# A change to a kernel

A Trainium2 kernel in raw Bass. Each change is traced through the code before it is run; then its result is given, and at the end why.

## The inputs

From the reference program:

~~~python
D_MODEL = 2048
BATCH = 1
SEQ = 256
DEPTH = 2
N_A_LAYERS = DEPTH // 2
N_B_LAYERS = DEPTH - N_A_LAYERS
RWKV_HEAD = 64
RWKV_HEADS = D_MODEL // RWKV_HEAD
D_DECAY_LORA = max(32, int(round(1.8 * D_MODEL ** 0.5 / 32)) * 32)
D_AAA_LORA = max(32, int(round(1.8 * D_MODEL ** 0.5 / 32)) * 32)
D_GATE_LORA = max(32, int(round(0.6 * D_MODEL ** 0.8 / 32)) * 32)
GN_EPS = 64e-5
MOBA_HEAD_DIM = 128
MOBA_HEADS = D_MODEL // MOBA_HEAD_DIM
MOBA_BLOCK = 256
MOBA_TOPK = 3
MOBA_Q_CHUNK = 32
NEG = -1e30
D_FF = ((8 * D_MODEL // 3 + 255) // 256) * 256
ALPHA = (2 * DEPTH) ** 0.25
BETA = (8 * DEPTH) ** -0.25
LN_EPS = 1e-5
kernel_name = "yoco_rwkv7_moba_deepnorm"
_drawn_inputs = setup_inputs
def setup_inputs(seed: int = 0) -> dict:
    key = jax.random.key(seed)
    ks = iter(jax.random.split(key, 40))
    f32 = jnp.float32
    D, F, H, N = D_MODEL, D_FF, RWKV_HEADS, RWKV_HEAD
    A, Bn = N_A_LAYERS, N_B_LAYERS
    HD = MOBA_HEADS * MOBA_HEAD_DIM
    def dense(shape, fan_in, scale=1.0):
        return jax.random.normal(next(ks), shape, f32) * (scale * fan_in ** -0.5)
    def noise(shape, s):
        return jax.random.normal(next(ks), shape, f32) * s
    ratio = jnp.arange(D, dtype=f32) / (D - 1)
    w0_base = -6.0 + 5.0 * ratio ** 0.85 + 0.5
    return {
        "x": jax.random.normal(next(ks), (BATCH, SEQ, D), f32),
        "a_mix": jax.random.uniform(next(ks), (A, 6, D), f32, 0.1, 0.9),
        "a_w_r": dense((A, D, D), D),
        "a_w_k": dense((A, D, D), D),
        "a_w_v": dense((A, D, D), D),
        "a_w_o": dense((A, D, D), D, BETA),
        "a_w0": w0_base[None, :] + noise((A, D), 0.1),
        "a_w1": dense((A, D, D_DECAY_LORA), D, 0.1),
        "a_w2": dense((A, D_DECAY_LORA, D), D_DECAY_LORA, 0.1),
        "a_a0": noise((A, D), 0.1),
        "a_a1": dense((A, D, D_AAA_LORA), D, 0.1),
        "a_a2": dense((A, D_AAA_LORA, D), D_AAA_LORA, 0.1),
        "a_g1": dense((A, D, D_GATE_LORA), D),
        "a_g2": dense((A, D_GATE_LORA, D), D_GATE_LORA),
        "a_k_k": 0.85 + noise((A, D), 0.02),
        "a_k_a": 1.0 + noise((A, D), 0.02),
        "a_r_k": -0.04 + noise((A, H, N), 0.02),
        "a_lnx_w": 1.0 + noise((A, D), 0.02),
        "a_lnx_b": noise((A, D), 0.02),
        "kv_w_k": dense((D, HD), D),
        "kv_w_v": dense((D, HD), D),
        "b_w_q": dense((Bn, D, HD), D),
        "b_w_o": dense((Bn, HD, D), HD, BETA),
        "ffn_w_gate": dense((DEPTH, D, F), D),
        "ffn_w_up": dense((DEPTH, D, F), D),
        "ffn_w_down": dense((DEPTH, F, D), F, BETA),
        "ln1_w": 1.0 + noise((DEPTH, D), 0.02),
        "ln1_b": noise((DEPTH, D), 0.02),
        "ln2_w": 1.0 + noise((DEPTH, D), 0.02),
        "ln2_b": noise((DEPTH, D), 0.02),
    }
def setup_inputs(seed=0):
    import zlib
    import numpy as np
    out = dict(_drawn_inputs(seed))
    spreads = {}
    factors = {'a_w1': 8.0,
     'a_w2': 8.0,
     'a_a0': 5.771,
     'a_a1': 8.0,
     'a_a2': 8.0,
     'a_k_k': 8.0,
     'a_k_a': 8.0,
     'a_r_k': 7.811,
     'a_lnx_w': 8.0,
     'a_lnx_b': 8.0}
    for name, (base, spread) in spreads.items():
        noise = np.random.default_rng([zlib.crc32(name.encode()), seed]).standard_normal(out[name].shape)
        drawn = base * np.exp(spread * noise) if base else spread * noise
        out[name] = __import__('jax').numpy.asarray(drawn.astype(out[name].dtype))
    for name, factor in factors.items():
        out[name] = (out[name] * factor).astype(out[name].dtype)
    return out
~~~

## The kernel

This version passes the check below. Parts that the changes do not touch are left out, as marked.

~~~python
from contextlib import ExitStack
import numpy as np
import concourse.bass as bass
from concourse import mybir
F32 = mybir.dt.float32
F32R = mybir.dt.float32r
ALU = mybir.AluOpType
ACT = mybir.ActivationFunctionType
AX = mybir.AxisListType
P = 128
D = 2048
T = 256
TT = T // P
KT = D // P
NB = 512
NJ = D // NB
FF = 5632
FT = FF // P
FB = FF // NB
KC = 2
RING = 4
CJ = KT // KC
CF = FT // KC
LR = 96
LG = 256
HD = 64
CHUNK = 64
PAIRS = D // P
LEVELS = 6
HEADS = 16
DEPTH = 2
ALPHA = float((2 * DEPTH) ** 0.25)
LN_EPS = 1e-5
GN_EPS = 64e-5
NEG = -1e30
SCALE = float(P) ** -0.5
DECAY = float(np.exp(-0.5))
C_ID, C_TI, C_TE, C_IND, C_AR, C_LM, C_BD, C_CAP = np.cumsum(
    [0, P, P, P, 2, 2 * P, LEVELS * P, P]).tolist()
C_END = C_CAP + 3 * P
# ... lines 41 to 61 left out
PH = {}
# ... lines 63 to 66 left out
    PH[_name] = (_c, _j)
    _c += _jobs * _per
    _j += _jobs
CHUNKS = _c
class Count:
    def __init__(self, sem):
        self.sem, self.base, self.n = sem, 0, 0
    def up(self, ins):
        ins.then_inc(self.sem, 1)
        self.n += 1
    def now(self, back=0):
        return self.base + (self.n - back)
    def enter(self, i, per):
        self.start, self.per = self.n, per
        self.base = i * per + self.start
        self.n = 0
    def leave(self, trips):
        assert self.n == self.per, (self.n, self.per)
        self.base, self.n = 0, self.start + trips * self.per
def trunk(nc, x, rows, rwkv_rows, lora, w, consts, ln_rows, y):
    with ExitStack() as ctx:
        def sem(name):
            return ctx.enter_context(nc.semaphore(name))
        def sb(name, shape, dt=F32, stack=ctx):
            return stack.enter_context(nc.sbuf_tensor(name, shape, dt))
        raw = sb("raw", [P, RING, KC, NB])
        whi = sb("whi", [P, RING, KC, NB], F32R)
        wlo = sb("wlo", [P, RING, KC, NB], F32R)
        ident = sb("ident", [P, P])
# ... lines 96 to 98 left out
        mv = sb("mv", [P, TT, 2])
        var = sb("var", [P, TT])
        rstd = sb("rstd", [P, TT])
# ... lines 102 to 107 left out
        ahi = sb("ahi", [P, KT, T], F32R)
        alo = sb("alo", [P, KT, T], F32R)
# ... lines 110 to 114 left out
        ps = ctx.enter_context(nc.psum_tensor("ps", [P, 8, NB], F32))
        def carve(base, at, *shape):
            n = int(np.prod(shape))
            v = base[:, at:at + n]
            if len(shape) == 1:
                return v
            names = "abcd"[:len(shape)]
            return v.rearrange(f"p ({' '.join(names)}) -> p {' '.join(names)}", **{q: n for q, n in zip(names[:-1], shape[:-1])})
        KB = 256
        K_ = carve(big, 0, TT, D)
        L_ = carve(big, 16 * KB, TT, D)
# ... lines 126 to 129 left out
        R_ = carve(big, 40 * KB, TT, D)
        V_ = carve(big, 56 * KB, TT, D)
        A_ = carve(big, 72 * KB, TT, D)
# ... lines 133 to 144 left out
        def tmp(*shape):
            n = int(np.prod(shape))
            place = next(p for p in places if p[1] + n <= p[2])
            place[1] += n
            return carve(place[0], place[1] - n, *shape)
        tri_i, tri_e, ind = tmp(P), tmp(P), tmp(2)
        mask_ar, mask_lv, mask_bd = tmp(2 * P), tmp(LEVELS, P), tmp(P)
        class Lane:
            def __init__(self, n):
# ... lines 154 to 160 left out
                PP = tmp(3, TT, P)
# ... lines 162 to 173 left out
        KN_ = carve(big, 88 * KB, TT, D)
# ... lines 175 to 177 left out
        H = carve(common, 0, TT, D)
        Zn = carve(common, 16 * KB, TT, D)
        ltmp = carve(common, 32 * KB, 2, KC, T)
        gtmp = carve(common, 32 * KB, TT, NB)
        wb = carve(big, 40 * KB, 2, D)
        Kn = carve(big, 40 * KB, TT, D)
        Vn = carve(big, 56 * KB, TT, D)
        Qn = carve(big, 72 * KB, TT, D)
        stg = [carve(big, (88 + 6 * n) * KB, 3, TT, 2 * P) for n in range(2)]
        QKT = [carve(big, (100 + 4 * n) * KB, 2, 4 * P) for n in range(2)]
        Sm = [carve(big, (108 + 3 * n) * KB, 2, 3 * P) for n in range(2)]
        PT = [carve(big, (114 + 3 * n) * KB, 2, 3 * P) for n in range(2)]
# ... lines 190 to 192 left out
        hi_done, split_done, chunk_used = sem("hi_done"), sem("split_done"), sem("chunk_used")
        bank_free = [sem("bank_free0"), sem("bank_free1")]
# ... lines 195 to 199 left out
        mix_done, mixhi_done, act_ready = sem("mix_done"), sem("mixhi_done"), sem("act_ready")
        dve_step, act_step = sem("dve_step"), sem("act_step")
        masks_in, g2_in, h0_in, wb_in, cap_in = (sem(n) for n in ("masks_in", "g2_in", "h0_in", "wb_in", "cap_in"))
# ... lines 203 to 208 left out
        gate_made, gated = sem("gate_made"), sem("gated")
        z_tr, z_tr_done = sem("z_tr"), sem("z_tr_done")
        xhat_done, ln_tr, ln_aff, ln_hi, h_done = (sem(n) for n in ("xhat_done", "ln_tr", "ln_aff", "ln_hi", "h_done"))
# ... lines 212 to 214 left out
        y_out = sem("y_out")
        block = ctx.enter_context(nc.Block())
        @block.sync
        def _(sp):
            def chunk(c, s, src):
                if not isinstance(c, int) or c >= RING:
                    sp.wait_ge(split_done, c - (RING - 1))
                sp.dma_start(raw[:, s], src.rearrange("(k p) n -> p k n", p=P)).then_inc(raw_landed[s], 16)
            def stream(c0, mats, kt, col):
                for n, m in enumerate(mats):
                    for j in range(kt // KC):
                        c = n * (kt // KC) + j
                        chunk(c0 + c, c % RING, m[j * KC * P:(j + 1) * KC * P, col])
            def blocks(c0, mats, kt, n):
                per = len(mats) * kt // KC
                if per % RING:
                    with sp.Fori(0, n // 2) as i:
                        for b in range(2):
                            for j in range(kt // KC):
                                c = b * (kt // KC) + j
                                chunk(i * (2 * per) + (c0 + c), c % RING,
                                      mats[0][j * KC * P:(j + 1) * KC * P, bass.ds(i * (2 * NB) + b * NB, NB)])
                else:
                    with sp.Fori(0, n) as i:
                        stream(i * per + c0, mats, kt, bass.ds(i * NB, NB))
            stream(0, [w["k"]], KT, slice(0, NB))
            for b in range(1, NJ):
                stream(b * CJ, [w["k"]], KT, slice(b * NB, (b + 1) * NB))
            blocks(PH["proj"][0] + NJ * CJ, [w["r"]], KT, NJ)
            blocks(PH["proj"][0] + 2 * NJ * CJ, [w["v"]], KT, NJ)
            blocks(PH["wo"][0], [w["o"]], KT, NJ)
            blocks(PH["up0"][0], [w["gate"][0], w["up"][0]], KT, FB)
            blocks(PH["down0"][0], [w["down"][0]], FT, NJ)
            for n, m in enumerate(("kv_k", "kv_v", "q")):
                blocks(PH["kvq"][0] + n * NJ * CJ, [w[m]], KT, NJ)
            blocks(PH["ao"][0], [w["ao"]], KT, NJ)
            blocks(PH["up1"][0], [w["gate"][1], w["up"][1]], KT, FB)
            blocks(PH["down1"][0], [w["down"][1]], FT, NJ)
            yv = y[0].rearrange("(t p) d -> p t d", p=P)
            for t in range(TT):
                sp.wait_ge(h_done, 3 * TT + t + 1)
                sp.dma_start(yv[:, t], H[:, t]).then_inc(y_out, 16)
            sp.wait_ge(y_out, 16 * TT)
        @block.gpsimd
        def _(pool):
            xv = x[0].rearrange("(t p) d -> p t d", p=P)
            nc.gpsimd.memset(idle[:], 0.0).then_inc(idle_set, 1)
            pool.wait_ge(idle_set, 1)
            def wait_aside(k, ready, value):
                pool.wait_ge(ready, value)
                nc.gpsimd.tensor_tensor(idle[:, k:k + 1], idle[:, 0:1], idle[:, 0:1], ALU.mult)
            nc.gpsimd.dma_start(ident[:], consts[:, C_ID:C_ID + P]).then_inc(id_in, 16)
            nc.gpsimd.dma_start(xn, xv).then_inc(x_in, 16)
            nc.gpsimd.dma_start(rowsn[0:6 * KT], rows).then_inc(rows_in, 16)
# ... lines 269 to 273 left out
            for dst, m, bias in ((w2, "w2", "w0"), (a2, "a2", "a0")):
                nc.gpsimd.dma_start(dst[0:LR], lora[m]).then_inc(wa2_in, 16)
                nc.gpsimd.dma_start(dst[LR:LR + 1], lora[bias]).then_inc(wa2_in, 16)
            pool.wait_ge(mix_done, 3 * (KT // KC))
            for n in range(NJ):
# ... lines 279 to 283 left out
            def load_par(cs):
                nc.gpsimd.dma_start(par, rwkv_rows[3:5, cs].partition_broadcast(P)).then_inc(par_in, 16)
# ... lines 286 to 291 left out
                def then(k, ins):
                    pstep.up(ins)
                    wait_aside(k, pool_step, pstep.now())
# ... lines 295 to 304 left out
            def mask_products(i):
                for ln, q in zip(lanes, lq):
                    pool.wait_ge(q["g_raw"], i + 1)
                    for n, x in ((1, 0), (1, 1), (0, 1)):
                        m = ln.G[:, n, x]
                        last = nc.gpsimd.tensor_tensor(m, m, mask_ar[:, x * P:(x + 1) * P].unsqueeze(1).broadcast_to([P, 4, P]), ALU.mult)
                    last.then_inc(q["g_set"], 1)
# ... lines 312 to 325 left out
            def load_wb(n, ready, value):
                pool.wait_ge(ready, value)
                nc.gpsimd.dma_start(wb, lnw(n)).then_inc(wb_in, 16)
# ... lines 329 to 331 left out
            def stage(i, s, which):
                cs = bass.ds(i * (4 * P) + 2 * s * P, 2 * P)
                if which == "qk":
                    nc.gpsimd.tensor_copy(stg[s][:, 0], Qn[:, :, cs])
                    nc.gpsimd.tensor_copy(stg[s][:, 1], Kn[:, :, cs]).then_inc(al[s]["qk_staged"], 1)
                else:
                    nc.gpsimd.tensor_copy(stg[s][:, 2], Vn[:, :, cs]).then_inc(al[s]["v_staged"], 1)
            for b in range(2):
                pool.wait_ge(bank_free[b], PH["ao"][1] // 2 + 1)
            for which in ("qk", "v"):
                for s in range(2):
# ... lines 343 to 347 left out
                        stage(i + 1, s, which)
            load_wb(2, al[1]["v_staged"], HEADS // 4)
            load_wb(3, chunk_used, CHUNKS)
        @block.tensor
        def _(pe):
            mm, tr = nc.tensor.matmul, nc.tensor.transpose
            def job(c, u, parity, kt, hi, lo):
                pe.wait_ge(bank_free[parity], u + 1)
                for ch in range(kt // KC):
                    s = (ch + (CF * parity if kt == FT else 0)) % RING
                    pe.wait_ge(split_done, c + (ch + 1))
                    for k2 in range(KC):
                        k = ch * KC + k2
                        for t in range(TT):
                            o, tok = ps[:, 2 * parity + t, :], slice(t * P, (t + 1) * P)
                            mm(o, hi[:, k, tok], whi[:, s, k2, :], start=(k == 0), stop=False)
                            mm(o, hi[:, k, tok], wlo[:, s, k2, :], start=False, stop=False)
                            last = mm(o, lo[:, k, tok], whi[:, s, k2, :], start=False, stop=(k == kt - 1))
                    last.then_inc(chunk_used, 1)
            def jobs(c0, j0, n, kt, hi, lo):
                per = kt // KC
                with pe.Fori(0, n // 2) as i:
                    for b in range(2):
                        job(i * (2 * per) + (c0 + b * per), i + j0 // 2, b, kt, hi, lo)
            pe.wait_ge(id_in, 16)
# ... lines 373 to 381 left out
            pe.wait_ge(rows_in, 32)
            tr(ps[:, 0, 0:6 * KT], rowsn[0:6 * KT], ident[0:6 * KT, 0:6 * KT]).then_inc(rows_made, 1)
            tr(ps[:, 2, 0:P], rowsl, ident[:]).then_inc(rows_made, 1)
            pe.wait_ge(xt_copied, KT // KC)
            pe.wait_ge(wa1_in, 32)
# ... lines 387 to 405 left out
                h, m = ((hw, w2), (ha, a2))[n // NJ]
                for t in range(TT):
                    last = mm(ps[:, 4 + 2 * (n % 2) + t, :], h[0:LR + 1, t * P:(t + 1) * P],
                              m[0:LR + 1, (n % NJ) * NB:(n % NJ + 1) * NB], start=True, stop=True)
                last.then_inc(lora2_made, 1)
            for n in range(3):
                pe.wait_ge(act_ready, (n + 1) * KT // KC)
                jobs(n * NJ * CJ, n * NJ, NJ, KT, ahi, alo)
            for b in range(2):
                pe.wait_ge(bank_free[b], 7)
            def rows_of(c):
                return c // 2, slice((c % 2) * CHUNK, (c % 2 + 1) * CHUNK)
            def blocks(out, lhs, rhs, **kw):
                for j in range(4):
                    last = mm(out(j), lhs(j), rhs(j), start=True, stop=True)
                return last
            def recur(i):
                one = i + 1
                both = [(lanes[s], lq[s], lanes[s].bank) for s in range(2)]
                def v_of(m):
                    return lambda j: m[:, j % 2, (j // 2) * HD:(j // 2 + 1) * HD]
# ... lines 427 to 479 left out
                def y_part(ln, b, n, rhs, j, **kw):
                    t, hh = j % 2, slice((j // 2) * HD, (j // 2 + 1) * HD)
                    return mm(ps[:, b + 3, t * P + hh.start:t * P + hh.stop], ln.G[:, n, 1, j, :], rhs[:, t, hh], skip_group_check=True, **kw)
# ... lines 483 to 485 left out
                for c in range(4):
# ... lines 487 to 500 left out
                    for ln, q, b in both:
# ... lines 502 to 504 left out
                        if c < 3:
                            mm(ps[:, b + 2, 0:P], ln.bh[rc, t, :], ln.U[rc, t, :], start=False, stop=True).then_inc(q["ps_made"], 1)
                    if c % 2:
                        for ln, q, b in both:
# ... lines 509 to 518 left out
            for n in range(NJ):
                if n >= 2:
                    pe.wait_ge(gated, n - 1)
                for t in range(TT):
                    for k in range(2):
                        last = mm(ps[:, 4 + 2 * (n % 2) + t, :], hg[:, k, t * P:(t + 1) * P], g2[:, k, n * NB:(n + 1) * NB], start=(k == 0), stop=(k == 1))
                last.then_inc(gate_made, 1)
            def transpose_act(src, made, made0, done, done0, first_wait):
                first_wait()
                for g in range(KT // KC):
                    if g >= 4:
                        pe.wait_ge(done, done0 + g - 3)
                    for k2 in range(KC):
                        for t in range(TT):
                            k = g * KC + k2
                            last = tr(ps[:, 4 + g % 4, k2 * T + t * P:k2 * T + (t + 1) * P], src[:, t, k * P:(k + 1) * P], ident[:])
                    last.then_inc(made, 1)
            transpose_act(R_, z_tr, 0, z_tr_done, 0, lambda: pe.wait_ge(gated, NJ))
            pe.wait_ge(z_tr_done, KT // KC)
            jobs(*PH["wo"], NJ, KT, ahi, alo)
            def norm_transposes(n):
                transpose_act(Zn, ln_tr, 0, ln_hi, n * KT // KC, lambda: pe.wait_ge(xhat_done, (n + 1) * TT))
                pe.wait_ge(ln_hi, (n + 1) * KT // KC)
            def ffn(layer):
                c0, j0 = PH[f"up{layer}"]
                u0 = layer * FB
                def h_transposes(i):
                    pe.wait_ge(bank_free[1], i + (j0 // 2 + 2 - u0))
                    for f in range(4):
                        for t in range(TT):
                            last = tr(ps[:, 4 + f // 2, (f % 2) * T + t * P:(f % 2) * T + (t + 1) * P], gtmp[:, t, f * P:(f + 1) * P], ident[:])
                    last.then_inc(h_tr, 1)
                job(c0, j0 // 2, 0, KT, ahi, alo)
                job(c0 + CJ, j0 // 2, 1, KT, ahi, alo)
                with pe.Fori(0, FB - 1) as i:
                    job(i * (2 * CJ) + (c0 + 2 * CJ), i + (j0 // 2 + 1), 0, KT, ahi, alo)
                    h_transposes(i + u0)
                    job(i * (2 * CJ) + (c0 + 3 * CJ), i + (j0 // 2 + 1), 1, KT, ahi, alo)
                    pe.wait_ge(hlo_done, i + (u0 + 1))
                h_transposes(u0 + FB - 1)
                pe.wait_ge(hlo_done, u0 + FB)
                jobs(*PH[f"down{layer}"], NJ, FT, hThi, hTlo)
            norm_transposes(0)
            ffn(0)
            norm_transposes(1)
            jobs(*PH["kvq"], 12, KT, ahi, alo)
            for b in range(2):
                pe.wait_ge(bank_free[b], PH["ao"][1] // 2 + 1)
            pe.wait_ge(cap_in, 16)
            with pe.Fori(0, HEADS // 4) as i:
                one = i + 1
                lane = [(al[s], 4 * s, stg[s], QKT[s], Sm[s], PT[s]) for s in range(2)]
# ... lines 571 to 593 left out
                        mm(ps[:, b + 2 + h, 0:T], v[:, 0], pt[:, h, 0:2 * P], start=True, stop=False, skip_group_check=True)
                        last = mm(ps[:, b + 2 + h, P:T], v[:, 1], pt[:, h, 2 * P:3 * P], start=False, stop=True, skip_group_check=True)
                    last.then_inc(q["o_made"], 1)
            for q in al:
                pe.wait_ge(q["olo_set"], HEADS // 4)
            jobs(*PH["ao"], NJ, KT, ahi, alo)
            norm_transposes(2)
            ffn(1)
        @block.scalar
        def _(act):
            A = nc.scalar.activation
            def split_hi(c, u, n):
                for ch in range(n):
                    s = ch % RING
                    act.wait_ge(raw_landed[s], (u + ch // RING + 1) * 16)
                    if not isinstance(c, int) or c + ch >= RING:
                        act.wait_ge(chunk_used, c + (ch - RING + 1))
                    nc.scalar.copy(whi[:, s], raw[:, s]).then_inc(hi_done, 1)
            for g in range(KT // KC):
                act.wait_ge(xt_made, g + 1)
                nc.scalar.copy(xT[:, g * KC:(g + 1) * KC, 1:T + 1], ps[:, 4 + g % 4, :].rearrange("p (k t) -> p k t", k=KC)).then_inc(xt_copied, 1)
            act.wait_ge(rows_made, 2)
            nc.scalar.copy(mixT[:], ps[:, 0, 0:6 * KT]).then_inc(bank_free[0], 1)
            nc.scalar.copy(lnT[:], ps[:, 2, 0:P]).then_inc(bank_free[1], 1)
            split_hi(0, 0, RING)
            act.wait_ge(lora1_made, 1)
            A(hw[0:LR], ps[0:LR, 4, 0:T], ACT.Tanh).then_inc(lora1_copied, 1)
            act.wait_ge(lora1_made, 2)
            nc.scalar.copy(ha[0:LR], ps[0:LR, 5, 0:T]).then_inc(lora1_copied, 1)
            act.wait_ge(lora1_made, 3)
            for m in range(2):
                A(hg[:, m], ps[:, 6 + m, 0:T], ACT.Sigmoid).then_inc(lora1_copied, 1)
            for n in range(2 * NJ):
                act.wait_ge(lora2_made, n + 1)
                dst = (L_, A_)[n // NJ][:, :, (n % NJ) * NB:(n % NJ + 1) * NB]
                A(dst, ps[:, 4 + 2 * (n % 2):6 + 2 * (n % 2), :], ACT.Sigmoid).then_inc(lora2_copied, 1)
            def project(c0, n, dst):
                with act.Fori(0, n // 2) as i:
                    for b in range(2):
                        split_hi(i * (2 * CJ) + (c0 + b * CJ + RING), i * (2 * CJ // RING) + (c0 + b * CJ + RING) // RING, CJ)
                        act.wait_ge(chunk_used, i * (2 * CJ) + (c0 + (b + 1) * CJ))
                        nc.scalar.copy(dst[:, :, bass.ds(i * (2 * NB) + b * NB, NB)], ps[:, 2 * b:2 * b + 2, :]).then_inc(bank_free[b], 1)
            def project_v(c0):
                for b in range(NJ):
                    c = c0 + b * CJ + RING
                    split_hi(c, c // RING, RING)
                    act.wait_ge(sq_asked, b + 1)
                    A(ntmp, KN_[:, :, b * NB:(b + 1) * NB], ACT.Square).then_inc(sq_done, 1)
                    split_hi(c + RING, c // RING + 1, RING)
                    act.wait_ge(chunk_used, c0 + (b + 1) * CJ)
                    nc.scalar.copy(V_[:, :, b * NB:(b + 1) * NB], ps[:, 2 * (b % 2):2 * (b % 2) + 2, :]).then_inc(bank_free[b % 2], 1)
            for n, dst in enumerate((K_, R_, V_)):
                for g in range(KT // KC):
                    act.wait_ge(mix_done, n * (KT // KC) + g + 1)
                    nc.scalar.copy(ahi[:, g * KC:(g + 1) * KC], mtmp[:, g % 2]).then_inc(mixhi_done, 1)
                if n < 2:
                    project(n * NJ * CJ, NJ, dst)
                else:
                    project_v(n * NJ * CJ)
            act.wait_ge(bank_free[0], 7)
            act.wait_ge(bank_free[1], 7)
            act.wait_ge(nk_done, NJ)
            def recur(i):
# ... lines 657 to 703 left out
            def quiet_jobs(c0, n, kt, last=False):
                per = kt // KC
                rounds = n // 2 - (1 if last else 0)
                if rounds:
                    with act.Fori(0, rounds) as i:
                        split_hi(i * (2 * per) + (c0 + RING), i * (2 * per // RING) + (c0 + RING) // RING, 2 * per)
                if last:
                    c = c0 + rounds * 2 * per + RING
                    split_hi(c, c // RING, 2 * per - RING)
            def norm_affine(n):
                for g in range(KT // KC):
                    act.wait_ge(ln_tr, n * (KT // KC) + g + 1)
                    if g >= 2 or n:
                        act.wait_ge(ln_hi, n * (KT // KC) + g - 1)
                    for k2 in range(KC):
                        k = g * KC + k2
                        ins = A(ltmp[:, g % 2, k2], ps[:, 4 + g % 4, k2 * T:(k2 + 1) * T], ACT.Identity,
                                scale=lnT[:, (n * 2) * KT + k:(n * 2) * KT + k + 1],
                                bias=lnT[:, (n * 2 + 1) * KT + k:(n * 2 + 1) * KT + k + 1])
                    ins.then_inc(ln_aff, 1)
            def ffn(layer):
                c0, _ = PH[f"up{layer}"]
                u0 = layer * FB
                def hidden_hi(i, f0):
                    act.wait_ge(h_tr, i + 1)
                    A(hThi[:, f0, :], ps[:, 4:6, :].rearrange("p a (k t) -> p (a k) t", k=2), ACT.Copy).then_inc(hhi_done, 1)
                split_hi(c0 + RING, c0 // RING + 1, CJ)
                act.wait_ge(chunk_used, c0 + CJ)
                A(gtmp, ps[:, 0:2, :], ACT.Silu).then_inc(bank_free[0], 1)
                split_hi(c0 + RING + CJ, c0 // RING + 1 + CJ // RING, CJ)
                act.wait_ge(h_done, (1 if layer == 0 else 3) * TT)
                with act.Fori(0, FB - 1) as i:
                    c = i * (2 * CJ) + (c0 + 2 * CJ)
                    u = i * (2 * CJ // RING) + (c0 + 2 * CJ) // RING
                    split_hi(c + RING, u + 1, CJ)
                    act.wait_ge(h_tr, i + (u0 + 1))
                    act.wait_ge(chunk_used, c + CJ)
                    A(gtmp, ps[:, 0:2, :], ACT.Silu).then_inc(bank_free[0], 1)
                    hidden_hi(i + u0, bass.ds(i * 4, 4))
                    split_hi(c + (RING + CJ), u + (1 + CJ // RING), CJ)
                hidden_hi(u0 + FB - 1, slice((FB - 1) * 4, FB * 4))
                quiet_jobs(PH[f"down{layer}"][0], NJ, FT, last=(layer == 1))
            quiet_jobs(PH["wo"][0], NJ, KT)
            norm_affine(0)
            ffn(0)
            norm_affine(1)
            act.wait_ge(h_done, 2 * TT)
            for n, dst in enumerate((Kn, Vn, Qn)):
                project(PH["kvq"][0] + n * NJ * CJ, NJ, dst)
            act.wait_ge(bank_free[0], PH["ao"][1] // 2 + 1)
            act.wait_ge(bank_free[1], PH["ao"][1] // 2 + 1)
            with act.Fori(0, HEADS // 4) as i:
                one = i + 1
                for s, q in enumerate(al):
                    act.wait_ge(q["nm_set"], one)
# ... lines 759 to 764 left out
                for s, q in enumerate(al):
                    act.wait_ge(q["pt_made"], one)
                    nc.scalar.copy(PT[s], ps[:, 4 * s:4 * s + 2, 0:3 * P]).then_inc(q["pt_set"], 1)
                for s, q in enumerate(al):
                    act.wait_ge(q["o_made"], one)
                    A(ahi[:, bass.ds(i * 4 + 2 * s, 2), :], ps[:, 4 * s + 2:4 * s + 4, 0:T], ACT.Copy).then_inc(q["ohi_set"], 1)
            quiet_jobs(PH["ao"][0], NJ, KT)
            norm_affine(2)
            ffn(1)
        @block.vector
        def _(dve):
            V = nc.vector
            step = Count(dve_step)
            def then(ins):
                step.up(ins)
                dve.wait_ge(dve_step, step.now())
            def rsqrt_seed(dst, src, t):
                I32 = mybir.dt.int32
                then(V.tensor_scalar(t.bitcast(I32), src.bitcast(I32), 1, None, ALU.logical_shift_right))
                then(V.tensor_scalar(dst.bitcast(I32), t.bitcast(I32), -1.0, float(0x5F3759DF), ALU.mult, ALU.add))
            def newton(dst, src, t):
                then(V.tensor_tensor(t, dst, dst, ALU.mult))
                then(V.scalar_tensor_tensor(out=t, in0=t, scalar=-0.5, in1=src, op0=ALU.mult, op1=ALU.mult))
                then(V.scalar_tensor_tensor(out=dst, in0=t, scalar=1.5, in1=dst, op0=ALU.add, op1=ALU.mult))
            def rsqrt(dst, src, t):
                rsqrt_seed(dst, src, t)
                for _ in range(3):
                    newton(dst, src, t)
            def split_lo(c, n, s0=0):
                for ch in range(n):
                    s = (s0 + ch) % RING
                    dve.wait_ge(hi_done, c + (ch + 1))
                    V.tensor_tensor(wlo[:, s], raw[:, s], whi[:, s].bitcast(F32), ALU.subtract).then_inc(split_done, 1)
# ... lines 798 to 806 left out
            def mixed(out, m, k):
                return V.scalar_tensor_tensor(out=out, in0=xxT[:, k], scalar=mixT[:, m * KT + k:m * KT + k + 1], in1=xT[:, k, 1:T + 1],
                                              op0=ALU.mult, op1=ALU.add)
# ... lines 810 to 816 left out
            def mix_split(n, m):
                for g in range(KT // KC):
                    if g >= 2 or n:
                        dve.wait_ge(act_ready, n * (KT // KC) + g - 1)
                    if g == 0 and n:
                        dve.wait_ge(chunk_used, n * NJ * CJ)
                    for k2 in range(KC):
                        ins = mixed(mtmp[:, g % 2, k2], m, g * KC + k2)
                    ins.then_inc(mix_done, 1)
                    if g:
                        tail(n, g - 1)
                tail(n, KT // KC - 1)
            def tail(n, g):
                dve.wait_ge(mixhi_done, n * (KT // KC) + g + 1)
                V.tensor_tensor(alo[:, g * KC:(g + 1) * KC], mtmp[:, g % 2], ahi[:, g * KC:(g + 1) * KC].bitcast(F32),
                                ALU.subtract).then_inc(act_ready, 1)
            def quiet(c0, n, kt=KT, last=False):
                per = kt // KC
                with dve.Fori(0, n // 2) as i:
                    split_lo(i * (2 * per) + (c0 + RING), 2 * per)
# ... lines 837 to 846 left out
                def by_head(m, v, op):
                    for t in range(TT):
                        last = V.tensor_tensor(m[:, t].rearrange("p (h i) -> p h i", i=HD), m[:, t].rearrange("p (h i) -> p h i", i=HD),
                                               v[:, 8 * t:8 * (t + 1)].unsqueeze(2).broadcast_to([P, 8, HD]), op)
                    return last
# ... lines 852 to 873 left out
            def bcast_row(v):
                return v.unsqueeze(1).broadcast_to([P, TT, v.shape[-1]])
# ... lines 876 to 882 left out
            def recur(i):
# ... lines 884 to 894 left out
                def level_mask(l):
                    return mask_lv[:, l].unsqueeze(1).broadcast_to([P, 4, P])
                for ln, q, b in both:
                    dve.wait_ge(q["g_made"], i * 2 + 1)
                    A = ln.G[:, 0, 0]
# ... lines 900 to 902 left out
                def take_x(l):
                    for ln, q, b in both:
                        dve.wait_ge(q["x_made"], i * (LEVELS - 1) + l)
                        V.tensor_copy(ln.X, ps[:, b + 1, :].rearrange("p (a b) -> p a b", a=4)).then_inc(q["x_set"], 1)
# ... lines 907 to 930 left out
                def heads(v):
                    return v.rearrange("p t (h i) -> p t h i", i=HD)
                def per_head(v):
                    return v.rearrange("p (t h) -> p t h", t=TT).unsqueeze(3).broadcast_to([P, TT, 4, HD])
# ... lines 935 to 961 left out
            def residual(c0, kt, n, last=False):
                per = kt // KC
                for b in range(NJ):
                    left = per if not (last and b == NJ - 1) else per - RING
                    first = c0 + b * per + RING
                    for ch in range(left):
                        s = (first + ch) % RING
                        dve.wait_ge(hi_done, first + ch + 1)
                        V.tensor_tensor(wlo[:, s], raw[:, s], whi[:, s].bitcast(F32), ALU.subtract).then_inc(split_done, 1)
                    dve.wait_ge(chunk_used, c0 + (b + 1) * per)
                    if b == 0 and n == 0:
                        dve.wait_ge(h0_in, 16)
                    cs = slice(b * NB, (b + 1) * NB)
                    V.scalar_tensor_tensor(out=Zn[:, :, cs], in0=H[:, :, cs], scalar=ALPHA, in1=ps[:, 2 * (b % 2):2 * (b % 2) + 2, :],
                                           op0=ALU.mult, op1=ALU.add).then_inc(bank_free[b % 2], 1)
                    dve.wait_ge(bank_free[b % 2], (c_jobs[n] + b) // 2 + 2)
                    for t in range(TT):
                        ins = V.bn_stats(stats[:, t, b, :], Zn[:, t, cs])
                then(ins)
                for t in range(TT):
                    then(V.bn_aggr(mv[:, t, :], stats[:, t]))
                then(V.tensor_scalar(var[:], mv[:, :, 1], LN_EPS, None, ALU.add))
                rsqrt(rstd[:], var[:], small[:, 8:8 + TT])
                for t in range(TT):
                    V.tensor_scalar(Zn[:, t], Zn[:, t], mv[:, t, 0:1], rstd[:, t:t + 1], ALU.subtract, ALU.mult).then_inc(xhat_done, 1)
            c_jobs = [PH["wo"][1], PH["down0"][1], PH["ao"][1], PH["down1"][1]]
            def norm_split(n):
                for g in range(KT // KC):
                    dve.wait_ge(ln_aff, n * (KT // KC) + g + 1)
                    k = slice(g * KC, (g + 1) * KC)
                    then(V.tensor_copy(ahi[:, k], ltmp[:, g % 2]))
                    V.tensor_tensor(alo[:, k], ltmp[:, g % 2], ahi[:, k].bitcast(F32), ALU.subtract).then_inc(ln_hi, 1)
            def natural(n):
                dve.wait_ge(wb_in, (n + 1) * 16)
                dve.wait_ge(xhat_done, (n + 1) * TT)
                for t in range(TT):
                    then(V.tensor_tensor(H[:, t], Zn[:, t], wb[:, 0], ALU.mult))
                    V.tensor_tensor(H[:, t], H[:, t], wb[:, 1], ALU.add).then_inc(h_done, 1)
            def ffn(layer):
                c0, j0 = PH[f"up{layer}"]
                u0 = layer * FB
                def multiply(c_end, up_seen):
                    dve.wait_ge(bank_free[0], up_seen)
                    dve.wait_ge(chunk_used, c_end)
                    V.tensor_tensor(gtmp, gtmp, ps[:, 2:4, :], ALU.mult).then_inc(bank_free[1], 1)
                def hidden_lo(i, f0):
                    dve.wait_ge(hhi_done, i + 1)
                    V.tensor_tensor(hTlo[:, f0, :], ps[:, 4:6, :].rearrange("p a (k t) -> p (a k) t", k=2),
                                    hThi[:, f0, :].bitcast(F32), ALU.subtract).then_inc(hlo_done, 1)
                natural(0 if layer == 0 else 2)
                split_lo(c0 + RING, 2 * CJ)
                with dve.Fori(0, FB - 1) as i:
                    c = i * (2 * CJ) + (c0 + 2 * CJ)
                    multiply(c, i + (j0 // 2 + 2))
                    split_lo(c + RING, CJ)
                    hidden_lo(i + u0, bass.ds(i * 4, 4))
                    split_lo(c + (RING + CJ), CJ)
                multiply(c0 + FB * 2 * CJ, j0 // 2 + FB + 1)
                hidden_lo(u0 + FB - 1, slice((FB - 1) * 4, FB * 4))
            residual(PH["wo"][0], KT, 0)
            norm_split(0)
            ffn(0)
            residual(PH["down0"][0], FT, 1)
            norm_split(1)
            natural(1)
            quiet(PH["kvq"][0], 12)
            dve.wait_ge(bank_free[0], PH["ao"][1] // 2 + 1)
            dve.wait_ge(bank_free[1], PH["ao"][1] // 2 + 1)
            dve.wait_ge(cap_in, 16)
            with dve.Fori(0, HEADS // 4) as i:
                step.enter(i, 2 * 3)
                one = i + 1
# ... lines 1034 to 1050 left out
                for s, q in enumerate(al):
                    dve.wait_ge(q["ohi_set"], one)
                    hs = bass.ds(i * 4 + 2 * s, 2)
                    V.tensor_tensor(alo[:, hs, :], ps[:, 4 * s + 2:4 * s + 4, 0:T], ahi[:, hs, :].bitcast(F32), ALU.subtract).then_inc(q["olo_set"], 1)
                step.leave(HEADS // 4)
            residual(PH["ao"][0], KT, 2)
            norm_split(2)
            ffn(1)
            residual(PH["down1"][0], FT, 3, last=True)
            natural(3)
_OUT = ((1, T, D), "float32")
def kernel(**inputs):
    import concourse.bacc as bacc
    from concourse.bass_utils import run_bass_kernel_spmd as run
    nc = bacc.Bacc("TRN2", target_bir_lowering=False, num_devices=1)
    arrays = {}
    def give(name, a):
        a = np.ascontiguousarray(a)
        arrays[name] = a
        return nc.dram_tensor(name, a.shape, mybir.dt.from_np(a.dtype), kind="ExternalInput").ap()
    i = {k: np.asarray(v) for k, v in inputs.items()}
    x = give("x", i["x"])
    rows = give("mix_rows", i["a_mix"][0].reshape(6 * KT, P))
    rwkv_rows = give("rwkv_rows", np.stack([i["a_k_k"][0], i["a_k_a"][0], i["a_r_k"][0].reshape(D), i["a_lnx_w"][0], i["a_lnx_b"][0]]))
    lora = {m: give("lora_" + m, i["a_" + m][0]) for m in ("w1", "w2", "a1", "a2", "g1", "g2")}
    lora.update({m: give("lora_" + m, i["a_" + m]) for m in ("w0", "a0")})
    w = {"r": give("w_r", i["a_w_r"][0]), "k": give("w_k", i["a_w_k"][0]), "v": give("w_v", i["a_w_v"][0]), "o": give("w_o", i["a_w_o"][0]),
         "kv_k": give("kv_k", i["kv_w_k"]), "kv_v": give("kv_v", i["kv_w_v"]), "q": give("w_q", i["b_w_q"][0]), "ao": give("w_ao", i["b_w_o"][0]),
         "gate": give("w_gate", i["ffn_w_gate"]), "up": give("w_up", i["ffn_w_up"]), "down": give("w_down", i["ffn_w_down"])}
    ln = give("ln_rows", np.stack([np.stack([np.stack([i[f"ln{n}_w"][l], i[f"ln{n}_b"][l]]) for n in (1, 2)]) for l in range(DEPTH)]))
    c = give("consts", constants())
    y = nc.dram_tensor("y", _OUT[0], F32, kind="ExternalOutput").ap()
    trunk(nc, x, rows, rwkv_rows, lora, w, c, ln, y)
    return run(nc, [arrays], core_ids=[0]).results[0]["y"]
~~~

## The check

Each version is built for the chip and then run in the instruction-level simulator with its race detector on. The run must end, and the outputs must be finite and agree with the reference within bounds. A version can fail by a data race, a semaphore race, a deadlock, NaN or inf, wrong values, a read of memory that it has not written, or a refusal by the build. The simulator fills memory that was never written with NaN and refuses most reads of bytes that still belong to an earlier tile. The race detector takes semaphore waits and drains, with what follows from them, as order. Queue order serves between TensorE's matmuls and transposes, except in the row-tile case below; on another engine it does not order a compute instruction's write after an earlier compute instruction's read, whatever the distance. It also counts as data races, when nothing orders them, two engines on one PSUM bank and 32-partition quadrant, reads included; two matmuls from different row tiles of one tiling mode into one bank and quadrant; and two Pool instructions in which different Q7 cores both read or both write the same 16 partitions, the cores being counted from each operand's start partition. A wait on an engine's compute instruction covers its earlier compute instructions. Most reads of SBUF or PSUM bytes last written under another tensor's name are refused, padding included.

## Change 1, to the kernel above

~~~diff
--- before.py
+++ after.py
@@ -251,10 +251,11 @@
             blocks(PH["up1"][0], [w["gate"][1], w["up"][1]], KT, FB)
             blocks(PH["down1"][0], [w["down"][1]], FT, NJ)
             yv = y[0].rearrange("(t p) d -> p t d", p=P)
-            for t in range(TT):
-                sp.wait_ge(h_done, 3 * TT + t + 1)
-                sp.dma_start(yv[:, t], H[:, t]).then_inc(y_out, 16)
-            sp.wait_ge(y_out, 16 * TT)
+            for b in range(NJ):
+                cs = slice(b * NB, (b + 1) * NB)
+                sp.wait_ge(h_done, 3 * TT + b + 1)
+                sp.dma_start(yv[:, :, cs], H[:, :, cs]).then_inc(y_out, 16)
+            sp.wait_ge(y_out, 16 * NJ)
         @block.gpsimd
         def _(pool):
             xv = x[0].rearrange("(t p) d -> p t d", p=P)
@@ -351,19 +352,38 @@
         @block.tensor
         def _(pe):
             mm, tr = nc.tensor.matmul, nc.tensor.transpose
+            def chunk(c, ch, parity, kt, hi, lo):
+                s = (ch + (CF * parity if kt == FT else 0)) % RING
+                pe.wait_ge(split_done, c + (ch + 1))
+                for k2 in range(KC):
+                    k = ch * KC + k2
+                    for t in range(TT):
+                        o, tok = ps[:, 2 * parity + t, :], slice(t * P, (t + 1) * P)
+                        mm(o, hi[:, k, tok], whi[:, s, k2, :], start=(k == 0), stop=False)
+                        mm(o, hi[:, k, tok], wlo[:, s, k2, :], start=False, stop=False)
+                        last = mm(o, lo[:, k, tok], whi[:, s, k2, :], start=False, stop=(k == kt - 1))
+                last.then_inc(chunk_used, 1)
             def job(c, u, parity, kt, hi, lo):
                 pe.wait_ge(bank_free[parity], u + 1)
                 for ch in range(kt // KC):
-                    s = (ch + (CF * parity if kt == FT else 0)) % RING
-                    pe.wait_ge(split_done, c + (ch + 1))
+                    chunk(c, ch, parity, kt, hi, lo)
+            def first_job(c, u, ready, ready0, src=None, made=None, src_ready=None):
+                def transposes(g):
+                    src_ready(g)
                     for k2 in range(KC):
-                        k = ch * KC + k2
                         for t in range(TT):
-                            o, tok = ps[:, 2 * parity + t, :], slice(t * P, (t + 1) * P)
-                            mm(o, hi[:, k, tok], whi[:, s, k2, :], start=(k == 0), stop=False)
-                            mm(o, hi[:, k, tok], wlo[:, s, k2, :], start=False, stop=False)
-                            last = mm(o, lo[:, k, tok], whi[:, s, k2, :], start=False, stop=(k == kt - 1))
-                    last.then_inc(chunk_used, 1)
+                            k = g * KC + k2
+                            last = tr(ps[:, 4 + g % 4, k2 * T + t * P:k2 * T + (t + 1) * P], src[:, t, k * P:(k + 1) * P], ident[:])
+                    last.then_inc(made, 1)
+                if src is not None:
+                    for g in range(4):
+                        transposes(g)
+                pe.wait_ge(bank_free[0], u + 1)
+                for ch in range(CJ):
+                    pe.wait_ge(ready, ready0 + ch + 1)
+                    chunk(c, ch, 0, KT, ahi, alo)
+                    if src is not None and ch + 4 < CJ:
+                        transposes(ch + 4)
             def jobs(c0, j0, n, kt, hi, lo):
                 per = kt // KC
                 with pe.Fori(0, n // 2) as i:
@@ -409,8 +429,10 @@
                               m[0:LR + 1, (n % NJ) * NB:(n % NJ + 1) * NB], start=True, stop=True)
                 last.then_inc(lora2_made, 1)
             for n in range(3):
-                pe.wait_ge(act_ready, (n + 1) * KT // KC)
-                jobs(n * NJ * CJ, n * NJ, NJ, KT, ahi, alo)
+                c, j = n * NJ * CJ, n * NJ
+                first_job(c, j // 2, act_ready, n * (KT // KC))
+                job(c + CJ, j // 2, 1, KT, ahi, alo)
+                jobs(c + 2 * CJ, j + 2, NJ - 2, KT, ahi, alo)
             for b in range(2):
                 pe.wait_ge(bank_free[b], 7)
             def rows_of(c):
@@ -523,22 +545,16 @@
                     for k in range(2):
                         last = mm(ps[:, 4 + 2 * (n % 2) + t, :], hg[:, k, t * P:(t + 1) * P], g2[:, k, n * NB:(n + 1) * NB], start=(k == 0), stop=(k == 1))
                 last.then_inc(gate_made, 1)
-            def transpose_act(src, made, made0, done, done0, first_wait):
-                first_wait()
-                for g in range(KT // KC):
-                    if g >= 4:
-                        pe.wait_ge(done, done0 + g - 3)
-                    for k2 in range(KC):
-                        for t in range(TT):
-                            k = g * KC + k2
-                            last = tr(ps[:, 4 + g % 4, k2 * T + t * P:k2 * T + (t + 1) * P], src[:, t, k * P:(k + 1) * P], ident[:])
-                    last.then_inc(made, 1)
-            transpose_act(R_, z_tr, 0, z_tr_done, 0, lambda: pe.wait_ge(gated, NJ))
-            pe.wait_ge(z_tr_done, KT // KC)
-            jobs(*PH["wo"], NJ, KT, ahi, alo)
-            def norm_transposes(n):
-                transpose_act(Zn, ln_tr, 0, ln_hi, n * KT // KC, lambda: pe.wait_ge(xhat_done, (n + 1) * TT))
-                pe.wait_ge(ln_hi, (n + 1) * KT // KC)
+            pe.wait_ge(gated, NJ)
+            c, j = PH["wo"]
+            first_job(c, j // 2, z_tr_done, 0, R_, z_tr, lambda g: None)
+            job(c + CJ, j // 2, 1, KT, ahi, alo)
+            jobs(c + 2 * CJ, j + 2, NJ - 2, KT, ahi, alo)
+            def normed_job(n, name):
+                c, j = PH[name]
+                first_job(c, j // 2, ln_hi, n * (KT // KC), Zn, ln_tr,
+                          lambda g: pe.wait_ge(xhat_done, n * NJ + g // (NJ // 2) + 1))
+                job(c + CJ, j // 2, 1, KT, ahi, alo)
             def ffn(layer):
                 c0, j0 = PH[f"up{layer}"]
                 u0 = layer * FB
@@ -548,8 +564,7 @@
                         for t in range(TT):
                             last = tr(ps[:, 4 + f // 2, (f % 2) * T + t * P:(f % 2) * T + (t + 1) * P], gtmp[:, t, f * P:(f + 1) * P], ident[:])
                     last.then_inc(h_tr, 1)
-                job(c0, j0 // 2, 0, KT, ahi, alo)
-                job(c0 + CJ, j0 // 2, 1, KT, ahi, alo)
+                normed_job(2 * layer, f"up{layer}")
                 with pe.Fori(0, FB - 1) as i:
                     job(i * (2 * CJ) + (c0 + 2 * CJ), i + (j0 // 2 + 1), 0, KT, ahi, alo)
                     h_transposes(i + u0)
@@ -558,10 +573,9 @@
                 h_transposes(u0 + FB - 1)
                 pe.wait_ge(hlo_done, u0 + FB)
                 jobs(*PH[f"down{layer}"], NJ, FT, hThi, hTlo)
-            norm_transposes(0)
             ffn(0)
-            norm_transposes(1)
-            jobs(*PH["kvq"], 12, KT, ahi, alo)
+            normed_job(1, "kvq")
+            jobs(PH["kvq"][0] + 2 * CJ, PH["kvq"][1] + 2, 10, KT, ahi, alo)
             for b in range(2):
                 pe.wait_ge(bank_free[b], PH["ao"][1] // 2 + 1)
             pe.wait_ge(cap_in, 16)
@@ -597,7 +611,6 @@
             for q in al:
                 pe.wait_ge(q["olo_set"], HEADS // 4)
             jobs(*PH["ao"], NJ, KT, ahi, alo)
-            norm_transposes(2)
             ffn(1)
         @block.scalar
         def _(act):
@@ -627,12 +640,12 @@
                 act.wait_ge(lora2_made, n + 1)
                 dst = (L_, A_)[n // NJ][:, :, (n % NJ) * NB:(n % NJ + 1) * NB]
                 A(dst, ps[:, 4 + 2 * (n % 2):6 + 2 * (n % 2), :], ACT.Sigmoid).then_inc(lora2_copied, 1)
-            def project(c0, n, dst):
+            def project(c0, n, dst, col=0):
                 with act.Fori(0, n // 2) as i:
                     for b in range(2):
                         split_hi(i * (2 * CJ) + (c0 + b * CJ + RING), i * (2 * CJ // RING) + (c0 + b * CJ + RING) // RING, CJ)
                         act.wait_ge(chunk_used, i * (2 * CJ) + (c0 + (b + 1) * CJ))
-                        nc.scalar.copy(dst[:, :, bass.ds(i * (2 * NB) + b * NB, NB)], ps[:, 2 * b:2 * b + 2, :]).then_inc(bank_free[b], 1)
+                        nc.scalar.copy(dst[:, :, bass.ds(i * (2 * NB) + (col + b * NB), NB)], ps[:, 2 * b:2 * b + 2, :]).then_inc(bank_free[b], 1)
             def project_v(c0):
                 for b in range(NJ):
                     c = c0 + b * CJ + RING
@@ -747,9 +760,16 @@
             norm_affine(0)
             ffn(0)
             norm_affine(1)
-            act.wait_ge(h_done, 2 * TT)
-            for n, dst in enumerate((Kn, Vn, Qn)):
-                project(PH["kvq"][0] + n * NJ * CJ, NJ, dst)
+            c = PH["kvq"][0]
+            for b in range(2):
+                split_hi(c + RING + b * CJ, (c + RING + b * CJ) // RING, CJ)
+                if b == 0:
+                    act.wait_ge(h_done, 2 * TT)
+                act.wait_ge(chunk_used, c + (b + 1) * CJ)
+                nc.scalar.copy(Kn[:, :, b * NB:(b + 1) * NB], ps[:, 2 * b:2 * b + 2, :]).then_inc(bank_free[b], 1)
+            project(c + 2 * CJ, 2, Kn, 2 * NB)
+            project(c + NJ * CJ, NJ, Vn)
+            project(c + 2 * NJ * CJ, NJ, Qn)
             act.wait_ge(bank_free[0], PH["ao"][1] // 2 + 1)
             act.wait_ge(bank_free[1], PH["ao"][1] // 2 + 1)
             with act.Fori(0, HEADS // 4) as i:
@@ -982,8 +1002,11 @@
                     then(V.bn_aggr(mv[:, t, :], stats[:, t]))
                 then(V.tensor_scalar(var[:], mv[:, :, 1], LN_EPS, None, ALU.add))
                 rsqrt(rstd[:], var[:], small[:, 8:8 + TT])
-                for t in range(TT):
-                    V.tensor_scalar(Zn[:, t], Zn[:, t], mv[:, t, 0:1], rstd[:, t:t + 1], ALU.subtract, ALU.mult).then_inc(xhat_done, 1)
+                for b in range(NJ):
+                    cs = slice(b * NB, (b + 1) * NB)
+                    for t in range(TT):
+                        ins = V.tensor_scalar(Zn[:, t, cs], Zn[:, t, cs], mv[:, t, 0:1], rstd[:, t:t + 1], ALU.subtract, ALU.mult)
+                    ins.then_inc(xhat_done, 1)
             c_jobs = [PH["wo"][1], PH["down0"][1], PH["ao"][1], PH["down1"][1]]
             def norm_split(n):
                 for g in range(KT // KC):
@@ -991,12 +1014,16 @@
                     k = slice(g * KC, (g + 1) * KC)
                     then(V.tensor_copy(ahi[:, k], ltmp[:, g % 2]))
                     V.tensor_tensor(alo[:, k], ltmp[:, g % 2], ahi[:, k].bitcast(F32), ALU.subtract).then_inc(ln_hi, 1)
-            def natural(n):
+            def natural(n, t):
                 dve.wait_ge(wb_in, (n + 1) * 16)
-                dve.wait_ge(xhat_done, (n + 1) * TT)
+                dve.wait_ge(xhat_done, (n + 1) * NJ)
+                then(V.tensor_tensor(H[:, t], Zn[:, t], wb[:, 0], ALU.mult))
+                V.tensor_tensor(H[:, t], H[:, t], wb[:, 1], ALU.add).then_inc(h_done, 1)
+            def natural_and_split(n, c0):
                 for t in range(TT):
-                    then(V.tensor_tensor(H[:, t], Zn[:, t], wb[:, 0], ALU.mult))
-                    V.tensor_tensor(H[:, t], H[:, t], wb[:, 1], ALU.add).then_inc(h_done, 1)
+                    split_lo(c0 + RING + 2 * t, 2, 2 * t % RING)
+                    natural(n, t)
+                split_lo(c0 + RING + 2 * TT, CJ - 2 * TT, 2 * TT % RING)
             def ffn(layer):
                 c0, j0 = PH[f"up{layer}"]
                 u0 = layer * FB
@@ -1008,8 +1035,8 @@
                     dve.wait_ge(hhi_done, i + 1)
                     V.tensor_tensor(hTlo[:, f0, :], ps[:, 4:6, :].rearrange("p a (k t) -> p (a k) t", k=2),
                                     hThi[:, f0, :].bitcast(F32), ALU.subtract).then_inc(hlo_done, 1)
-                natural(0 if layer == 0 else 2)
-                split_lo(c0 + RING, 2 * CJ)
+                natural_and_split(2 * layer, c0)
+                split_lo(c0 + RING + CJ, CJ)
                 with dve.Fori(0, FB - 1) as i:
                     c = i * (2 * CJ) + (c0 + 2 * CJ)
                     multiply(c, i + (j0 // 2 + 2))
@@ -1023,8 +1050,9 @@
             ffn(0)
             residual(PH["down0"][0], FT, 1)
             norm_split(1)
-            natural(1)
-            quiet(PH["kvq"][0], 12)
+            natural_and_split(1, PH["kvq"][0])
+            split_lo(PH["kvq"][0] + RING + CJ, CJ)
+            quiet(PH["kvq"][0] + 2 * CJ, 10)
             dve.wait_ge(bank_free[0], PH["ao"][1] // 2 + 1)
             dve.wait_ge(bank_free[1], PH["ao"][1] // 2 + 1)
             dve.wait_ge(cap_in, 16)
@@ -1057,7 +1085,12 @@
             norm_split(2)
             ffn(1)
             residual(PH["down1"][0], FT, 3, last=True)
-            natural(3)
+            dve.wait_ge(wb_in, 4 * 16)
+            for b in range(NJ):
+                cs = slice(b * NB, (b + 1) * NB)
+                dve.wait_ge(xhat_done, 3 * NJ + b + 1)
+                then(V.tensor_tensor(H[:, :, cs], Zn[:, :, cs], bcast_row(wb[:, 0, cs]), ALU.mult))
+                V.tensor_tensor(H[:, :, cs], H[:, :, cs], bcast_row(wb[:, 1, cs]), ALU.add).then_inc(h_done, 1)
 _OUT = ((1, T, D), "float32")
 def kernel(**inputs):
     import concourse.bacc as bacc
~~~

### Trace

**Step 1. Hunks in order.**
- SP tail: y goes out in NJ=4 column blocks; waits `h_done` 3*TT+b+1, then `y_out` 64.
- PE: `job` is split into `chunk`; new `first_job` interleaves transposes (banks 4..7) with matmuls (banks 0,1) under a per-group `ready` wait.
- PE projections: each of three phases is `first_job`, `job`, `jobs(..., NJ-2)`.
- PE wo: `transpose_act` is replaced by `first_job` on R_, `z_tr`, `z_tr_done`.
- PE `normed_job` replaces `norm_transposes` plus the first two jobs of up0, kvq, up1.
- ACT: `project` gains `col`; the first two kvq jobs are unrolled, with `h_done` waited after the first `split_hi`.
- DVE: `xhat_done` counts 4 per norm; `natural` handles one t; `natural_and_split` interleaves; `quiet` covers 10 kvq jobs; the last norm works by column block.

**Step 2. y output.** `h_done` gets TT=2 from each of three naturals, so 6, then 4 from the final loop. SP waits 7, 8, 9, 10. Increment 7+b sits on the add for columns b*512..+511, both t, exactly what `H[:, :, cs]` reads. `y_out` ends at 4*16=64. The DMA has 128 partitions in dim 0 on the SBUF side and a contiguous last dim. Closed.

**Step 3. Projections.** Could chunk 0 read ahi or alo too soon? `act_ready` n*8+ch+1 is put on the alo subtract of group ch, which itself waits `mixhi_done` for ahi group ch. Groups hold KC=2 k values, and chunk ch reads k=2ch, 2ch+1. Phase 1's ahi writes follow `dve.wait_ge(chunk_used, n * NJ * CJ)`=32, all of phase 0. Job indexes: n=1 gives c=32, u=2 for both parities; `jobs(48, 6, 2)` gives u=3. Chunks 32, 40, 48, 56 are covered. `Fori(0, 1)` has one trip, i=0. The DVE call order of `mix_split` and the splits is partly left out; PE only consumes from both, and an early chunk can only raise `chunk_used` sooner. The 32 that the next mix awaits is still reached after all of this phase's `act_ready`.

**Step 4. Transpose bank reuse.** `transposes(0..3)` fill banks 4..7. `transposes(ch+4)` follows `pe.wait_ge(ready, ready0 + ch + 1)`, the old g-3 rule with g=ch+4. For g=4, bank 4 needs group 0 finished: `ln_hi` n*8+1 is on the DVE subtract after `ln_aff`, hence after ACT's bank read. Each group writes four 128-column pieces, 512 fp32, one bank. Banks 0,1 hold the open accumulation; the transposes are in other banks, so they clear none of its bits. The Trainium skill's PSUM page bounds clearing to the bank written. Closed.

**Step 5. Who last read banks 4..7 before the first four transposes?** Norm 0: `z_tr_done` 8 was awaited by wo's first job. Norms 1 and, in the previous layer, the hidden transposes: `hlo_done` u0+FB. Norm 2: `olo_set` HEADS//4. For z: `gated` NJ, as before.

**Step 6. Does wo start too early in banks 0,1?** wo has j=12, so `bank_free[0]` 7 is already met; the recurrence readers must be covered by `gated` NJ. The old code also had `z_tr_done` 8 between. The gate and recurrence consumers are partly left out. Gated R_ results depend on the completed recurrence, and chunk 0 additionally waits `z_tr_done` 1. Whether `z_tr_done` covers both ahi and alo is also unprinted; it was the only wait before wo's matmuls, and per group it was the release of the bank. This stays a small doubt.

**Step 7. Can norm and FFN deadlock?** Take up0, c=c0. Its first four chunks are already split into hi and lo: ACT's `quiet_jobs` of wo made the hi splits and the residual the lo splits, both running RING ahead here. PE transposes 0..3, consumes chunk 0 on `ln_hi` 1, transposes 4, and so on; transpose 7 follows chunk 3. Thus `norm_split` reaches 8 without chunk 4. DVE then takes `split_lo(c0+4, 2, 0)`, waiting `hi_done` c0+6; ACT has finished `norm_affine` and needs `chunk_used` c0+1, c0+2. Both exist. After natural t=0 come c0+6, c0+7 at slots 2,3, then natural t=1, then c0+8..c0+11 at slots 0..3. `split_lo(c0+12, 8)` ends at c0+20, the old end. Closed.

**Step 8. kvq on ACT.** If `h_done` 4 were awaited before any splitting, DVE's natural(1) would stall on `hi_done`. The new order splits eight first. Its last hi split needs `chunk_used` c+8, whose lo split follows both naturals; those need only hi splits through c+7, with `chunk_used` at most c+4. So there is no circle. wb and Kn both start at 40*KB; the first Kn write follows `act.wait_ge(h_done, 2 * TT)`, so natural(1)'s reads of wb are done. Columns: 0, 512, then `project(c+16, 2, Kn, 1024)` writes 1024 and 1536. Vn starts at c+32, Qn at c+64. DVE counts 8+8+80=96 chunks, matching 12*8. PE: two jobs and `jobs(+16, +2, 10)`, also 12.

**Step 9. xhat_done.** Group g reads columns 256g..256g+255, in block g//2; the wait is n*4+g//2+1. The increment is on t=1's op, and a wait covers the earlier t=0 op on DVE. Later blocks write other columns. `natural` waits (n+1)*4 before reading full rows. The next norm's writes of mv, rstd and stats therefore come after the scalar reads have been waited for. Lines of Pool's `load_wb(0)` and `load_wb(1)` are left out; no printed line other than the changed ones waits on `xhat_done`.

**Step 10. Aliases.** ltmp and gtmp share common at 32*KB. The first Silu write waits `chunk_used` c0+8; PE's eighth chunk waited `ln_hi` 8 of this norm, so DVE's ltmp reads are complete. hThi writes still follow ACT's `h_done` TT or 3*TT. Zn is rewritten by the next residual only after `chunk_used` counts that imply the transposes, and natural's Zn read is waited by `then`.

**Step 11. Final norm operands.** `bcast_row(wb[:, 0, cs])` is [P,2,512] by `unsqueeze(1)` and broadcast, the same shape as `Zn[:, :, cs]`; everything is in SBUF. It waits `wb_in` 64 and `xhat_done` 13..16, the multiply is waited by `then` before the in-place add, and earlier H reads were waited through `bank_free` in the residual. Closed.

**Step 12. Weighing.** No printed line yields a fault. The riskiest new access is chunk ch reading ahi and alo while later groups are being made; `pe.wait_ge(ready, ready0 + ch + 1)` closes it. The remaining risk is in unprinted recurrence, z and `load_wb` lines, where a data race would be the likely failure. The forecast is a pass.

Verdict before the run: it passes the check (chance of passing: 87 in 100).

### Result

The version passed the check.

## Why change 1 passed

A near version deadlocked:

~~~text
DeadlockException: Deadlock detected!
simulate(): machine quiescent with 31 timeline(s) still parked — deadlock:
  core 0 I-11136: parked on SemWait { wait: SyncWait { sync_type: semaphore, id: 104, ant_name: Some("hi_done"), wait_mode: sem_ge_imm, wait_value: Some(397), wait_reg: None }, receive_overhead_ns: 7 }
  core 0 I-11962: parked on SemWait { wait: SyncWait { sync_type: semaphore, id: 105, ant_name: Some("split_done"), wait_mode: sem_ge_reg, wait_value: None, wait_reg: Some("SP_tmp_804") }, receive_overhead_ns: 0 }
[cut]
~~~

From that version to this one:

~~~diff
--- before.py
+++ after.py
@@ -641,10 +641,10 @@
                 dst = (L_, A_)[n // NJ][:, :, (n % NJ) * NB:(n % NJ + 1) * NB]
                 A(dst, ps[:, 4 + 2 * (n % 2):6 + 2 * (n % 2), :], ACT.Sigmoid).then_inc(lora2_copied, 1)
-            def project(c0, n, dst):
+            def project(c0, n, dst, col=0):
                 with act.Fori(0, n // 2) as i:
                     for b in range(2):
                         split_hi(i * (2 * CJ) + (c0 + b * CJ + RING), i * (2 * CJ // RING) + (c0 + b * CJ + RING) // RING, CJ)
                         act.wait_ge(chunk_used, i * (2 * CJ) + (c0 + (b + 1) * CJ))
-                        nc.scalar.copy(dst[:, :, bass.ds(i * (2 * NB) + b * NB, NB)], ps[:, 2 * b:2 * b + 2, :]).then_inc(bank_free[b], 1)
+                        nc.scalar.copy(dst[:, :, bass.ds(i * (2 * NB) + (col + b * NB), NB)], ps[:, 2 * b:2 * b + 2, :]).then_inc(bank_free[b], 1)
             def project_v(c0):
                 for b in range(NJ):
@@ -761,7 +761,14 @@
             ffn(0)
             norm_affine(1)
-            act.wait_ge(h_done, 2 * TT)
-            for n, dst in enumerate((Kn, Vn, Qn)):
-                project(PH["kvq"][0] + n * NJ * CJ, NJ, dst)
+            c = PH["kvq"][0]
+            for b in range(2):
+                split_hi(c + RING + b * CJ, (c + RING + b * CJ) // RING, CJ)
+                if b == 0:
+                    act.wait_ge(h_done, 2 * TT)
+                act.wait_ge(chunk_used, c + (b + 1) * CJ)
+                nc.scalar.copy(Kn[:, :, b * NB:(b + 1) * NB], ps[:, 2 * b:2 * b + 2, :]).then_inc(bank_free[b], 1)
+            project(c + 2 * CJ, 2, Kn, 2 * NB)
+            project(c + NJ * CJ, NJ, Vn)
+            project(c + 2 * NJ * CJ, NJ, Qn)
             act.wait_ge(bank_free[0], PH["ao"][1] // 2 + 1)
             act.wait_ge(bank_free[1], PH["ao"][1] // 2 + 1)
~~~

The easiest place to break is the handover at kvq. DVE's `natural_and_split` calls `split_lo(c0 + RING + 2 * t, 2, 2 * t % RING)` before `natural(n, t)`, so its first `h_done` increment of that norm needs new hi splits. The near version's scalar engine ran `act.wait_ge(h_done, 2 * TT)` before any kvq `split_hi` beyond the four chunks that `quiet_jobs` of down0 had split ahead. That is a circle: ACT needs `h_done` 4, DVE needs a hi split.

The message fits. With kvq at chunk 392, the first lo wait is `hi_done` 392+4+1 = 397, the value parked on. The message does not name the engine of I-11136, but in the printed code only DVE waits on `hi_done`. The register name `SP_tmp_804` marks I-11962 as SP's ring wait on `split_done`.

The passing version runs `split_hi(c + RING + b * CJ, (c + RING + b * CJ) // RING, CJ)` first and waits `h_done` only `if b == 0:` after it. Both naturals need `hi_done` only to 400, and those hi splits need `chunk_used` only to 396, which the four chunks split ahead supply once `ln_hi` arrives. The wait still precedes the first Kn copy, which shares 40 * KB with `wb` that natural(1) reads. The rule, that an engine blocked on a wait issues nothing later, follows from the code's semaphore order and the message.

On a chip. No chip run of this version is shown, and a pass in the simulator leaves that open.

The trace in hindsight. The forecast was right, and step 8 decided it: it named this very stall and the order that prevents it. Two statements are false. Step 8, "whose lo split follows both naturals": `chunk_used` c+8 needs the lo split of chunk c+7, counted from 0, which follows natural t=0 and comes before t=1. The conclusion stands, since DVE needs only `hi_done` c+8 for it. Step 6, "it was the only wait before wo's matmuls": the old code also waited `gated` NJ and `bank_free`. Steps 3, 6 and 9 touched left-out lines (mix call order, the z path, `load_wb`); the pass settles those doubts for the simulator only.

To carry over. When splits that feed a ring are moved ahead of the instruction that raises a semaphore, check every engine that waits on that semaphore before making those splits, and count how far each side can get on the chunks already in the ring.
